# Modulated block: RWKV, gated-delta, GLA and short-convolution mixers with FFN

A Trainium2 kernel in Tile, and a series of changes to it. Each change is traced through the code, then its result is given.

The kernel normalises and modulates a context and an input sequence of 256 tokens, projects them with weights split into a high and a low part, and runs four kinds of sequence mixer before an output projection and an FFN. The list `ORDER` fixes the sequence of steps; the lower-case mixer steps `rw`, `gd` and `gl` work on the context (`s == 0`) and leave states in DRAM, and `RW`, `GD` and `GL` (`s == 1`) start from those states. Two streams, "a" for `rwkv` and "b" for `gdn` and `gla`, are interleaved: `in_parts` runs a step's `front`, then the pending `back` of the same stream, then `mid`, and leaves the new `back` in `rest[stream]`. Results go through `put_y`: into the DRAM tile `Y` until `YY0` creates `yH` and `yL`, and directly into those afterwards; a loop after the steps reloads what was stored. The tile framework places the waits between engines and hands a tag's slot from one tile to the next once the earlier tile's accesses are done.

## The inputs

The reference program's inputs, by name, type and shape:

~~~text
x: float32 [1, 256, 2048]
c: float32 [1, 2048]
ctx: float32 [1, 256, 2048]
c_ctx: float32 [2048]
ada_w: float32 [1, 2048, 12288]
ada_b: float32 [1, 12288]
norm1_g: float32 [1, 2048]
norm2_g: float32 [1, 2048]
w_in: float32 [1, 2048, 6848]
w_out: float32 [1, 2048, 2048]
gla_a_up: float32 [1, 2, 16, 256]
gla_a_b: float32 [1, 2, 256]
gla_norm_g: float32 [1, 128]
gdn_conv: float32 [1, 3, 1536]
gdn_a_log: float32 [1, 2, 4]
gdn_dt_bias: float32 [1, 2, 4]
gdn_norm_g: float32 [1, 128]
sc_conv: float32 [1, 3, 512]
rw_mu_rkv: float32 [1, 2, 1536]
rw_mu_wa: float32 [1, 2, 64]
rw_w0: float32 [1, 2, 512]
rw_w2: float32 [1, 2, 32, 512]
rw_a0: float32 [1, 2, 512]
rw_a2: float32 [1, 2, 32, 512]
rw_g2: float32 [1, 96, 512]
rw_kk: float32 [1, 512]
rw_ka: float32 [1, 512]
rw_rk: float32 [1, 8, 64]
rw_gn_w: float32 [1, 512]
rw_gn_b: float32 [1, 512]
ffn_w_gu: float32 [1, 2048, 11264]
ffn_w_down: float32 [1, 5632, 2048]
final_g: float32 [2048]
~~~

## The kernel

This version passes the check below. Parts that the changes do not touch are left out, as marked.

~~~python
import math
from contextlib import ExitStack
import numpy as np
import concourse.bass as bass
import concourse.tile as tile
from concourse import mybir
from concourse._compat import with_exitstack
F32 = mybir.dt.float32
F32R = mybir.dt.float32r
AF = mybir.ActivationFunctionType
ALU = mybir.AluOpType
PSUM = bass.MemoryType.PSUM
DRAM = bass.MemoryType.DRAM
P = 128
D = 2048
KT = D // P
T = 256
FFN = 5632
FT = FFN // P
EPS = 1e-6
GN_EPS = 64e-5
RW_S = math.exp(-0.5)
RW_M = 32.0 * RW_S
BIG = 1.0e30
NR, ND = 4, 1
OFF = dict(g_q=0, g_k=256, g_v=512, g_r=1024, g_lo=1536, d_q=1552, d_k=2064, d_v=2576, d_z=3088,
           d_a=3600, c_b=3616, c_c=4128, c_h=4640, r_r=5152, r_k=5664, r_v=6176, r_wa=6688, r_g=6720)
SMALLS = ((OFF["g_lo"], 32, 0), (OFF["d_a"], 32, 32), (OFF["r_wa"], 64, 64))
ORDER = ("rw0:-50 pd3 pd2:550 pd1 gd0:650 pg0 gd1 pg1:-150 XX0 rw1 gl0 gd3 rw3 gd2:500 gl1:400 "
         "rw2:-150 PD0 PR0:-200 XX1 GD0:-100 RW0:50 PR1 PD3 PD1:150 RW1 FF0:-100 PR2:350 PR3:-750 "
         "GD1 RW2 PD2:-1100 GD2:200 RW3 YY0:-450 GD3 PG1 PG0:-350 SC0:-250 GL0:50 GL1:-150 "
         "SC2:-3400 SC3:150 SC1").split()
LEVS = (16, 32, 64)
TILES = ([("small", 0)] + [(n, i) for n, k in (
    ("r_k", 4), ("r_v", 4), ("r_r", 4), ("d_k", 4), ("d_v", 4), ("d_q", 4), ("d_z", 4), ("g_k", 2), ("g_q", 2),
    ("g_v", 4), ("g_r", 4), ("r_g", 1), ("c_c", 4), ("c_h", 4), ("c_b", 4)) for i in range(k)])
TIDX = {t: i for i, t in enumerate(TILES)}
RUNS = [(n, NR) for n in ("r_k", "r_v")] + [(n, ND) for n in ("d_k", "d_v")]
EARLY = [(n, i) for n, k in RUNS for i in range(k)]
NE = len(EARLY) + 1
def _const_array():
    parts, off, n = [], {}, 0
    def add(name, a):
        nonlocal n
        off[name] = n
        parts.append(np.ascontiguousarray(a, dtype=np.float32))
        n += a.shape[1]
    i = np.arange(P)[:, None]
# ... lines 49 to 76 left out
CONSTS, COFF = _const_array()
NCONST = CONSTS.shape[1]
# ... lines 79 to 87 left out
POFF, NPAR = _param_layout()
def _pack_params(a):
    out = np.zeros((P, NPAR), np.float32)
    def put(name, v):
        v = np.asarray(v)
        cols = v.reshape(-1, P).T
        out[:, POFF[name]:POFF[name] + cols.shape[1]] = cols
    put("c", a["c"]); put("cc", a["c_ctx"])
    put("n1g", a["norm1_g"]); put("n2g", a["norm2_g"]); put("adab", a["ada_b"])
    put("mu", a["rw_mu_rkv"]); put("w0", a["rw_w0"]); put("a0", a["rw_a0"])
    put("kk", a["rw_kk"]); put("ka", a["rw_ka"]); put("rk", a["rw_rk"])
    put("gnw", a["rw_gn_w"]); put("gnb", a["rw_gn_b"])
    put("conv", a["gdn_conv"]); put("scconv", a["sc_conv"]); put("ab", a["gla_a_b"])
    put("glag", a["gla_norm_g"]); put("gdng", a["gdn_norm_g"])
    out[64:128, POFF["mus"]:POFF["mus"] + 2] = np.asarray(a["rw_mu_wa"]).reshape(2, 64).T
    out[32:40, POFF["dtb"]] = np.asarray(a["gdn_dt_bias"]).reshape(8)
    out[32:40, POFF["alog"]] = np.asarray(a["gdn_a_log"]).reshape(8)
    return out
def _pack_small(a):
    out = np.zeros((P, 3072), np.float32)
    out[64:96, :1024] = np.asarray(a["rw_w2"]).reshape(2, 32, 512).transpose(1, 0, 2).reshape(32, 1024)
    out[96:128, 1024:2048] = np.asarray(a["rw_a2"]).reshape(2, 32, 512).transpose(1, 0, 2).reshape(32, 1024)
    out[0:16, 2048:2560] = np.asarray(a["gla_a_up"]).reshape(2, 16, 256).transpose(1, 0, 2).reshape(16, 512)
    out[32:128, 2560:3072] = np.asarray(a["rw_g2"]).reshape(96, 512)
    return out
def _pack_w_in(w):
    def cols(n, i):
        if n == "small":
            return np.concatenate([w[:, c0:c0 + k] for c0, k, _ in SMALLS], 1)
        return w[:, OFF[n] + i * P:OFF[n] + (i + 1) * P]
    tiles = np.stack([cols(*t).reshape(KT, P, P).transpose(1, 0, 2) for t in TILES])
    early = np.concatenate([cols(*t).reshape(KT, P, P) for t in [("small", 0)] + EARLY], 2)
    return np.ascontiguousarray(tiles.reshape(len(TILES) * P, KT * P)), np.ascontiguousarray(early.reshape(KT * P, -1))
def _pack_ada(w):
    a = w.reshape(KT, P, 6, KT, P)
    first = a[:, :, 0:2].transpose(3, 1, 0, 2, 4).reshape(KT * P, KT * 2 * P)
    later = w[:, 2 * D:5 * D].reshape(KT, P, 3, 4, 4, P).transpose(2, 4, 0, 1, 3, 5).reshape(3 * 4 * KT * P, 512)
    last = w[:, 5 * D:].reshape(KT * P, 4, 512).transpose(1, 0, 2).reshape(4 * KT * P, 512)
    later = np.concatenate([later, last])
    return np.ascontiguousarray(first), np.ascontiguousarray(later)
def _pack_ffn(w_gu, w_down, w_out):
    gu = w_gu.reshape(KT, P, 2, FT, P).transpose(3, 2, 1, 0, 4).reshape(FT * 2 * P, KT * P)
    down = w_down.reshape(FT // 2, 2, P, 4, 512).transpose(3, 0, 2, 1, 4).reshape(4 * (FT // 2) * P, 1024)
    wo = w_out.reshape(KT, P, 4, 512).transpose(2, 0, 1, 3).reshape(4 * KT * P, 512)
    return tuple(np.ascontiguousarray(t) for t in (gu, down, wo))
@with_exitstack
def block_kernel(ctx: ExitStack, tc: tile.TileContext, x, cx, ada_first, ada_later, ada_b, w_in, w_early, w_out,
                 w_gu, w_down, final_g, consts, params, small, out):
    nc = tc.nc
    V, A, G, TE = nc.vector, nc.scalar, nc.gpsimd, nc.tensor
    cnt = [0]
    def nm(s):
        cnt[0] += 1
        return f"{s}_{cnt[0]}"
    sub = {}
    def mk(pool, shape, tag, bufs=None, dt=F32):
        pool = sub.get(tag[:3], pool) if pool is sub.get("mx") else pool
        return pool.tile(list(shape), dt, tag=tag, name=nm(tag), bufs=bufs)
    def act(o, i, f, scale=1.0, bias=0.0):
        return A.activation(o, i, f, bias=bias, scale=scale)
    def acopy(o, i, scale=None):
        if scale is None:
            A.activation(o, i, AF.Copy)
        else:
            A.activation(o, i, AF.Copy, scale=scale)
    def tt(o, a, b, op, e=None):
        (e or V).tensor_tensor(out=o, in0=a, in1=b, op=op)
    def ts(o, a, s1, op0, s2=None, op1=None, e=None):
        if s2 is None:
            (e or V).tensor_scalar(out=o, in0=a, scalar1=s1, scalar2=None, op0=op0)
        else:
            (e or V).tensor_scalar(out=o, in0=a, scalar1=s1, scalar2=s2, op0=op0, op1=op1)
    def stt(o, a, s, b, op0, op1, e=None):
        (e or V).scalar_tensor_tensor(out=o, in0=a, scalar=s, in1=b, op0=op0, op1=op1)
    def mm(o, l, r, start=True, stop=True):
        return TE.matmul(o, l, r, start=start, stop=stop)
    def bcast(ap, axis, n):
        a = ap.unsqueeze(axis)
        shp = list(a.shape)
        shp[axis] = n
        return a.to_broadcast(shp)
    MUL, ADD, SUB, MIN, MAX = ALU.mult, ALU.add, ALU.subtract, ALU.min, ALU.max
    keep = ctx.enter_context(tc.tile_pool(name="keep", bufs=1))
    dram = ctx.enter_context(tc.tile_pool(name="scr", bufs=1, space=DRAM))
    wpool = ctx.enter_context(tc.tile_pool(name="wpool", bufs=1))
# ... lines 173 to 183 left out
    def pc(name, i=0, n=1, lo=0, hi=P):
        return par[lo:hi, POFF[name] + i:POFF[name] + i + n]
# ... lines 186 to 189 left out
    def wraw():
        return mk(wp[0], [P, wp[1]], "wraw", wp[3])
    def split(raw, who, pool=None):
        n = 2 if pool else wp[2]
        h = mk(pool or wp[0], [P, wp[1]], "wh", n, F32R)
        l = mk(pool or wp[0], [P, wp[1]], "wl", n, F32R)
        n = 2 if wp[1] == 1024 else 1
        w = wp[1] // n
        for i in range(n):
            sl = slice(i * w, (i + 1) * w)
            acopy(h[:, sl], raw[:, sl])
            tt(l[:, sl], raw[:, sl], h.bitcast(F32)[:, sl], SUB, e=who)
        return h, l
    def logsig(o, zin, tmp, lo=0, hi=P, bias=0.0, badd=None):
# ... lines 204 to 208 left out
        else:
            ts(o, zin, badd, ADD, 0.0, MIN)
            tt(o, o, tmp, SUB)
    def rsqrt(o, i, scale, eps):
        act(o, i, AF.Ln, scale=scale, bias=cst[eps])
        act(o, o, AF.Exp, scale=-0.5)
    gate_dram = mk(dram, [1, D], "gated")
    def ada_pieces(ci, bank_of, tmp):
        st = {}
        def piece(j, kt):
# ... lines 219 to 226 left out
            for g in range(4):
                mm(ps[32 * g:32 * g + 32, j * P:(j + 1) * P], sc[:, kt, :], rv[:, g], kt == 0, kt == KT - 1)
        def finish():
            ps = st["ps"]
            row = wraw()
            if ci == 2:
                G.memset(row, 0.0)
                for g in range(4):
                    nc.sync.dma_start(row[32 * g:32 * g + 1, :], ada_b[0:1, ci * D + g * 512: ci * D + (g + 1) * 512])
                tt(row, ps, row, ADD)
                for g in range(4):
                    nc.sync.dma_start(gate_dram[0:1, g * 512:(g + 1) * 512], row[32 * g:32 * g + 1, :])
                return
            acopy(row, ps)
            pt = bank_of([P, 4, 4, 32])
            for b in range(4):
                TE.transpose(pt[:, b].rearrange("p a c -> p (a c)"), row[:, b * P:(b + 1) * P], ident)
            t = modB if ci == 3 else modA
            tt(t[:, 2, :].rearrange("p (g b) -> p g b", b=4), pt[:, :, :, 0].rearrange("p b g -> p g b"),
               pc("adab", ci * 16, 16).rearrange("p (g b) -> p g b", b=4), ADD)
            if ci == 4:
                stt(t[:, 2, :], t[:, 2, :], 1.0, pc("n2g", 0, 16), ADD, MUL)
        return [lambda j=j, kt=kt: piece(j, kt) for j in range(4) for kt in range(KT)] + [finish]
    def rstd_of(src, tmp, n):
        junk = mk(tmp, [P, D], "junk", 1)
        ss = mk(tmp, [P, 1], "ss", 2)
        A.activation(junk, src, AF.Square, accum_out=ss)
        rsqrt(ss, ss, 1.0 / n, "eps")
        return ss
    XR = {}
    zb = mk(keep, [P, P], "zb", dt=mybir.dt.bfloat16)
    V.memset(zb, 0.0)
    def open_bank(flat):
        n = flat.shape[-1]
        mm(flat, zb[:, :P], zb[:, 0:1].to_broadcast([P, n]), True, False)
        return lambda: mm(flat, zb[:, :P], zb[:, 0:1].to_broadcast([P, n]), False, True)
    mix = ExitStack()
    kp = mix.enter_context(tc.tile_pool(name="kp", bufs=1, reuse_waits="tile"))
    C = mk(kp, [P, NCONST - P], "consts")
    sw = mk(kp, [P, 3072], "sw")
    def cc(name, n=P):
        return C[:, COFF[name] - P:COFF[name] - P + n]
# ... lines 269 to 279 left out
        def __init__(self, pool, tag, shape, n):
            self.t = []
            for i in range(n):
                t = mk(pool, shape, f"{tag}{i}")
                G.memset(t, 0.0)
                self.t.append(t)
            self.i = 0
        def next(self):
            self.i += 1
            return self.t[self.i % len(self.t)]
    bd = [Ring(kp, f"bd{i}_", [P, 4, 2, 64], 1) for i in range(4)]
    nT = tc.tile_pool(name="nT", bufs=1, side="right")
# ... lines 292 to 296 left out
    hd = hand.enter_context(tc.tile_pool(name="hand", bufs=1, side="right", reuse_waits="tile"))
    sm0 = mk(hd, [P, T], "sm0")
    HAND = {}
    with ExitStack() as st:
        s0 = st.enter_context(tc.tile_pool(name="s0", bufs=1))
        ps0 = st.enter_context(tc.tile_pool(name="ps0", bufs=1, space=PSUM))
# ... lines 303 to 312 left out
        xnT = mk(s0, [P, KT, T], "xnT")
        def normed(src, q):
            xs = []
            for j in range(2):
# ... lines 317 to 322 left out
        def turn(xs, k2):
            pt = mk(ps0, [P, 2, T], "pt", 1)
            for kk in range(2):
                for j in range(2):
                    TE.transpose(pt[:, kk, j * P:(j + 1) * P],
                                 xs[j][:, (2 * k2 + kk) * P:(2 * k2 + kk + 1) * P], ident)
            return pt
        with tc.tile_pool(name="s1", bufs=1, reuse_waits="tile") as s1:
# ... lines 331 to 333 left out
        s2 = st.enter_context(tc.tile_pool(name="s2", bufs=1, reuse_waits="tile"))
# ... lines 335 to 399 left out
    def gate_bc(i, dst):
        nc.sync.dma_start(dst, gate_dram[i].partition_broadcast(P))
    def col_products(ps, wh, wl, a, first, last):
        both = [lambda: mm(ps, wh, a, first, last), lambda: mm(ps[:, 0], wl, a[:, 0], False, False)]
        for f in both[::-1] if last else both:
            f()
    def row_products(acc, aH, aL, wh, wl, first, last, j):
        ah, al = aH[:, j * P:(j + 1) * P], aL[:, j * P:(j + 1) * P]
        mm(acc[j], ah, wh, first, False)
        mm(acc[j], ah, wl, False, False)
        mm(acc[j], al, wh, False, last)
    Y = mk(dram, [16, P, T], "Yd")
    with mix:
# ... lines 413 to 415 left out
        def runsum(o, i, d, z):
            V.tensor_tensor_scan(out=o[:, ::1 - 2 * d], data0=z, data1=i[:, ::1 - 2 * d], initial=0.0,
                                 op0=MUL, op1=ADD)
# ... lines 419 to 427 left out
        SD = {}
        def put_state(key, t):
            SD[key] = mk(dram, [P, P], "sd_" + "_".join(map(str, key)))
            A.dma_start(SD[key], t)
        def get_state(key, tag):
            t = mk(mx, [P, P], tag, 2)
            nc.sync.dma_start(t, SD[key])
            return t
        pb = mix.enter_context(tc.tile_pool(name="pb", bufs=1, space=PSUM))
        mx = mix.enter_context(tc.tile_pool(name="mx", bufs=1, reuse_waits="tile"))
        sub["mx"] = mx
        cur = ["b"]
        def PB(shape, tag="e"):
            tag = tag if tag == "big" else tag + cur[0]
            return mk(pb, shape, tag, 2 if tag in ("big", "ea") else 1)
# ... lines 443 to 452 left out
        def load_nT():
# ... lines 454 to 462 left out
            H, L = [], []
            for kt in range(KT):
# ... lines 465 to 475 left out
                stt(l, n, b, h.bitcast(F32), ADD, SUB)
                H.append(h)
                L.append(l)
            return H, L
        feed = []
        def proj(nHL, which):
            r0 = TIDX[which] * P
            H, L = nHL
            ps = PB([P, T], "big")
            for hf in range(4):
                with tc.high_priority():
                    raw = wraw()
                    nc.sync.dma_start(raw, w_in[r0:r0 + P, hf * 512:(hf + 1) * 512])
                    wh, wl = split(raw, V)
                for f in feed[:2]:
                    f()
                del feed[:2]
                for k in range(4):
                    kt = hf * 4 + k
                    a, b = wh[:, k * P:(k + 1) * P], wl[:, k * P:(k + 1) * P]
                    mm(ps, a, H[kt], kt == 0, False)
                    mm(ps, a, L[kt], False, False)
                    mm(ps, b, H[kt], False, kt == KT - 1)
            return ps
        def pcol(nHL, name, i):
            return proj(nHL, (name, i))
        def t1(tag, bufs=1):
            return mk(mx, [P, T], tag, bufs)
        def spill(nHL, name, i, s=1):
            t = t1("xs", 2)
            acopy(t, pcol(nHL, name, i))
            dst = mk(dram, [P, T], f"xr{s}_{name}{i}")
            nc.sync.dma_start(dst, t)
            XR[s, name, i] = dst
        def fetch(name, i, tag, bufs=1, s=1):
            t = t1(tag, bufs)
            if (s, name, i) in XR:
                nc.sync.dma_start(t, XR[s, name, i])
            else:
                G.tensor_copy(t, HAND[name])
            return t
        def sigmoid(o):
            act(o, o, AF.Exp, scale=-1.0)
            act(o, o, AF.Ln, bias=cst["one"])
            act(o, o, AF.Exp, scale=-1.0)
        def silu_to(o, z, tag):
            tmp = t1(tag, 1)
            ts(tmp, z, -87.0, MAX)
            sigmoid(tmp)
            tt(o, z, tmp, MUL)
        def unit_groups(lowers):
            groups = {}
            for u, low in enumerate(lowers):
                groups.setdefault(low, []).append(u)
            return groups
        def small_inverses(nL, lowers):
            iv = "iv" + cur[0]
            groups = unit_groups(lowers)
            dq = mk(mx, [P, 4, 32], iv + "Q", 1)
            for q in range(4):
                sl = slice(32 * q, 32 * q + 32)
                acopy(dq[sl], nL[sl, :, sl])
            dg = mk(mx, [P, 4, 16], iv + "D", 1)
            ts(dg, dq[:, :, 0:16], even, MUL)
            stt(dg, dq[:, :, 16:32], odd, dg, MUL, ADD)
            dx = mk(mx, [P, 4, 15], iv + "d", 1)
            for low, us in groups.items():
                us_ = slice(us[0], us[-1] + 1)
                a, b = (dg[:, us_, 0:15], dg[:, us_, 14::-1]) if low else (dg[:, us_, 1:16], dg[:, us_, 15:0:-1])
                ts(dx[:, us_], b, lo8, MUL)
                stt(dx[:, us_], a, hi8, dx[:, us_], MUL, ADD)
            sel = mk(mx, [P, 4, 8, 15], iv + "R", 1)
            tt(sel, bcast(dx, 2, 8), row8.unsqueeze(1).unsqueeze(3).to_broadcast([P, 4, 8, 15]), MUL)
            pr = PB([P, 480])
            mm(pr, ones16, sel.rearrange("p u i j -> p (u i j)"))
            bc_ = mk(mx, [P, 4, 8, 15], iv + "C", 1)
            acopy(bc_.rearrange("p u i j -> p (u i j)"), pr)
            Xc = mk(mx, [P, 4, 16], iv + "Xc", 2)
            for low, us in groups.items():
                G.tensor_copy(Xc[:, us[0]:us[-1] + 1], bcast(id16 if low else id16r, 1, len(us)))
            w_ = mk(mx, [P, 4, 16], iv + "w", 1)
            for st in range(15):
                n = i = 15 - st
                e = bc_[:, :, st, 0:n] if i >= 8 else bc_[:, :, i, 14:14 - n:-1]
                tt(w_[:, :, 0:n], e, Xc[:, :, i:i + 1].to_broadcast([P, 4, n]), MUL)
                tt(Xc[:, :, 0:n], Xc[:, :, 0:n], w_[:, :, 0:n], ADD)
            return Xc
        def inverse(nL, Xc, levels, lowers, rhs=None, out=None, w=P):
            iv = "iv" + cur[0]
            idb = bcast(ident, 1, 4)
            X = mk(mx, [P, 4, P], iv + "X", 2)
# ... lines 567 to 572 left out
            XT = mk(mx, [P, 4, P], *nxt)
# ... lines 574 to 577 left out
            for b in levels:
# ... lines 579 to 600 left out
                W = mk(mx, [P, 4, P], iv + "W", 1)
# ... lines 602 to 606 left out
                if not last and (rhs is None or b != levels[-2]):
# ... lines 608 to 612 left out
                    XT = XTn
                acopy(Xn, px)
                X = Xn
            return X
        def smalls(sm):
            cur[0] = "b"
            smd = []
# ... lines 620 to 686 left out
            return dict(smd=smd, cum=cum, beta=beta, nb=nb, nbe=nbe, kes=kes, dec=dec)
        def rw_gates(p, d, sm):
            z = mk(mx, [P, 2, T], "rw_z", 1)
            for i, n in enumerate(("w0", "a0")):
# ... lines 691 to 697 left out
            return cu, z[:, 1]
        def shift(o, src, col_i, d):
            acopy(o, src, scale=om_mu[:, col_i:col_i + 1])
            mu = pc("mu", col_i)
            if d == 0:
                stt(o[:, 1:], src[:, :T - 1], mu, o[:, 1:], MUL, ADD)
            else:
                stt(o[:, :T - 1], src[:, 1:], mu, o[:, :T - 1], MUL, ADD)
        def c64(ap):
            return ap.rearrange("p (c t) -> p c t", t=64)
        def halves(dst, src, eng):
            for hh in range(2):
                sl = slice(64 * hh, 64 * hh + 64)
                if eng is A:
                    acopy(dst[sl, :, hh, :], src[sl])
                elif eng is G:
                    ts(dst[sl, :, hh, :], src[sl], 1.0, MUL, e=G)
                else:
                    V.tensor_copy(dst[sl, :, hh, :], src[sl])
        rest = dict(a=None, b=None)
        def in_parts(stream, front, mid, back):
            front()
            finish(stream)
            mid()
            rest[stream] = back
        def finish(stream):
            if rest[stream]:
                rest[stream]()
                rest[stream] = None
        yt, parked = [], []
        def put_y(i, y):
            if not yt:
                A.dma_start(Y[i], y)
                parked.append(i)
                return
            acopy(yt[0][i], y)
            tt(yt[1][i], y, yt[0][i].bitcast(F32), SUB)
        def rwkv(p, s, raw, sm):
            com = {}
            def front(d, v):
                cur[0] = "a"
                if d == 0:
                    com.update(raw())
                cu, a = rw_gates(p, d, sm)
                k = t1("rw_k")
                shift(k, com["k"], d * 12 + 4 + p, d)
                sq = t1("rw_sq")
                act(sq, k, AF.Square, scale=pc("kk", p))
                pn = PB([P, T])
                mm(pn, onesbd, sq)
                ri = sq
                rsqrt(ri, pn, 1.0, "eps")
                kk = t1("rw_kk")
                stt(kk, k, pc("kk", p), ri, MUL, MUL)
                km = ri
                ts(km, a, pc("ka", p), MUL, om_ka[:, p:p + 1], ADD, e=G)
# ... lines 754 to 765 left out
                KK, LM = bd[0].next(), bdLM.next()
                v.update(KK=KK, LM=LM)
                for hh in range(2):
                    sl = slice(64 * hh, 64 * hh + 64)
                    tt(KK[sl, :, hh, :], c64(kk)[sl], ep[sl, :, 1 - lo:65 - lo], MUL)
                BK = v["BK"] = mk(mx, [P, 4, 2, 64], "rw_BK", 1)
                stt(BK[:, :, 0, :], c64(akk), -1.0, c64(em), MUL, MUL)
                tt(BK[:, :, 1, :], c64(kp_), c64(em), MUL)
                pl = PB([P, 4, P])
                for c in range(4):
                    mm(pl[:, c], f2(KK[:, c]), f2(BK[:, c]))
                plv = pl.rearrange("p c (q j) -> p (c q) j", q=2)
                for hh in range(2):
                    sl = slice(64 * hh, 64 * hh + 64)
                    tt(LM[sl, :, :, hh, :].rearrange("p c q j -> p (c q) j"), plv[sl],
                       bcast(strict[d][sl], 1, 8), MUL)
                v["nL"] = LM[:, :, 0].rearrange("p c h j -> p c (h j)")
                v["Xc"] = small_inverses(v["nL"], [d == 0] * 4)
            def mid(d, v):
                cur[0] = "a"
                lo = 1 if d == 0 else 0
                KK, BK = v["KK"], v["BK"]
                NB, KB, VB = (r.next() for r in bd[1:])
                vv = t1("rw_v")
                shift(vv, com["v"], d * 12 + 8 + p, d)
                halves(NB, BK[:, :, 0, :], V)
                halves(KB, BK[:, :, 1, :], V)
                halves(VB, c64(vv), A)
                if s == 1:
                    r = t1("rw_r")
                    shift(r, com["r"], d * 12 + p, d)
                    IR = v["IR"] = mk(mx, [P, 4, 2, 64], "rw_IR", 1)
                    G.tensor_copy(IR[:, :, 0, :], bcast(istack, 1, 4))
                    tt(IR[:, :, 1, :], c64(r), v["ep"][:, :, lo:lo + 64], MUL)
                    rk = t1("rw_sq")
                    stt(rk, r, pc("rk", p), v["kp"], MUL, MUL)
                    pr = PB([P, T])
                    mm(pr, onesbd, rk)
                    if d == 0:
                        com["bonus"] = t1("rw_bonus")
                        tt(com["bonus"], pr, vv, MUL)
                    else:
                        tt(rk, pr, vv, MUL)
                        tt(com["bonus"], com["bonus"], rk, ADD, e=G)
                pv = PB([P, 4, P])
                for c in range(4):
                    TE.transpose(pv[:, c], f2(VB[:, c]), ident)
                v["vt"] = mk(mx, [P, 4, P], "rw_vt", 1)
                acopy(v["vt"], pv)
                pk = PB([P, 4, P])
                for c in range(4):
                    TE.transpose(pk[:, c], f2(KK[:, c]), ident)
                v["kt"] = mk(mx, [P, 4, P], "rw_kt", 1)
                acopy(v["kt"], pk)
                for t, tag in ((NB, "rw_na"), (KB, "rw_ka")):
                    pt, o = PB([P, 4, P]), mk(mx, [P, 4, P], tag, 1)
                    for c in range(4):
                        if s == 1:
                            mm(pt[:, c], f2(t[:, c]), f2(v["IR"][:, c]))
                        else:
                            TE.transpose(pt[:, c], f2(t[:, c]), ident)
                    if s == 1:
                        tt(o, pt, bcast(caus[d], 1, 4), MUL)
                    else:
                        for hh in range(2):
                            sl = slice(64 * hh, 64 * hh + 64)
                            acopy(o[sl, :, :64], pt[sl, :, sl])
                    v[tag] = o
            def back(d, v):
# ... lines 835 to 837 left out
                KH, EB = bdKh.next(), bdE.next()
                if s == 1 and d == 0:
                    com["y"] = t1("rw_y")
                F = mk(mx, [P, 4, P], "rw_F", 1)
# ... lines 842 to 857 left out
                if s == 1:
                    Q = mk(mx, [P, 4, 64], "rw_Q", 1)
                    tt(Q, pe[:, :, 64:P], v["IR"][:, :, 1, :], ADD)
                S = get_state(("rw", p, d), f"rw_S{d}") if s == 1 else None
                order = (0, 1, 2, 3) if d == 0 else (3, 2, 1, 0)
                yc = c64(com["y"]) if s == 1 else None
                for n, c in enumerate(order):
                    pc_ = PB([P, 64 + P], "l")
                    po, pS = pc_[:, :64], pc_[:, 64:]
                    if n < 3 or s == 0:
                        mm(pS, f2(KH[:, c]), vt[:, c], True, S is None)
                        if S is not None:
                            mm(pS, f2(EB[:, c]), S, False, True)
                    if s == 1:
                        mm(po, vt[:, c], Ah[:, c], True, False)
                        mm(po, S, Q[:, c], False, True)
                    if n < 3 or s == 0:
                        S = mk(mx, [P, P], f"rw_S{d}", 2)
                        ts(S, pS, v["dcol"][:, c:c + 1], MUL)
                    if s == 1 and d == 0:
                        acopy(yc[:, c], po)
                    elif s == 1:
                        tt(yc[:, c], yc[:, c], po, ADD)
                if s == 0:
                    put_state(("rw", p, d), S)
                elif d == 1:
                    finale()
            def finale():
                y = com["y"]
                pm = PB([P, T], "l")
                mm(pm, onesbd, y)
# ... lines 889 to 895 left out
                ts(y, y, pc("gnw", p), MUL, pc("gnb", p), ADD)
                tt(y, y, com["bonus"], ADD, e=G)
                pg = PB([P, T], "l")
                mm(pg, sw[:, 2560 + p * P:2560 + (p + 1) * P], com["g"])
                yo = t1("y_o", 2)
                tt(yo, y, pg, MUL)
                put_y(12 + p, yo)
            def f2(ap):
                return ap.rearrange("p a b -> p (a b)")
# ... lines 905 to 916 left out
        def gdn(h, s, raw, sm):
            com = {}
            lowers = [True, True, False, False]
            def cvs(ps, ti, tag):
                t = t1("gd_c", 1)
                conv(t, ps, [pc("conv", tap * 12 + ti * 4 + h) for tap in range(3)], s)
                o = t1(tag, 1)
                silu_to(o, t, "gd_silu")
                return o
            def l2(t, scale):
                sq = t1("gd_sq", 1)
                act(sq, t, AF.Square)
# ... lines 929 to 933 left out
                else:
                    stt(t, t, scale, sq, MUL, MUL)
            def decays():
                pbc = PB([P, 2, T])
                for d in range(2):
                    r = d * 4 + h
                    mm(pbc[:, d], ident[:, 32 + r:33 + r].to_broadcast([P, P]), sm["smd"][d])
                return pbc
            def front():
                cur[0] = "b"
                com.update(raw())
                k = cvs(com["k"], 1, "gd_k")
                v = cvs(com["v"], 2, "gd_v")
                l2(k, 1.0)
                tok = mk(mx, [P, 4, P], "gd_tok", 2)
                pt = PB([P, 4, P])
                for c in range(2):
                    TE.transpose(pt[:, c], k[:, c * P:(c + 1) * P], ident)
                    TE.transpose(pt[:, 2 + c], v[:, c * P:(c + 1) * P], ident)
                acopy(tok, pt)
                pk = PB([P, 2, P])
                for c in range(2):
                    sl = slice(c * P, (c + 1) * P)
                    mm(pk[:, c], k[:, sl], k[:, sl])
                kk = mk(mx, [P, 2, P], "gd_kk", 1)
                V.tensor_copy(kk, pk)
                pbc = decays()
                dl = mk(mx, [P, 4, P], "gd_dl", 2)
                for d in range(2):
                    for c in range(2):
                        cs = sm["cum"][:, d, h, c:c + 1]
                        V.scalar_tensor_tensor(out=dl[:, d * 2 + c], in0=pbc[:, d, c * P:(c + 1) * P], scalar=cs,
                                               in1=dlm[d], op0=SUB, op1=SUB)
                act(dl, dl, AF.Exp, scale=-1.0)
                for d in range(2):
                    for c in range(2):
                        u = d * 2 + c
                        stt(dl[:, u], kk[:, c], sm["nb"][:, d, h, c:c + 1], dl[:, u], MUL, MUL)
                com.update(kn=k, tok=tok, nL=dl, Xc=small_inverses(dl, lowers))
            def mid():
                cur[0] = "b"
                tok = com["tok"]
                R = com["R"] = mk(mx, [P, 4, 2, P], "gd_R", 1)
                for d in range(2):
                    for c in range(2):
                        u = d * 2 + c
                        ts(R[:, u, 0], tok[:, c], sm["kes"][:, d, h, c:c + 1], MUL, e=G)
                if s == 0:
                    return
                k = com["kn"]
                q = cvs(com["q"], 0, "gd_q")
                l2(q, P ** -0.5)
                pk = PB([P, 2, P])
                for c in range(2):
                    sl = slice(c * P, (c + 1) * P)
                    mm(pk[:, c], k[:, sl], q[:, sl])
                kq = mk(mx, [P, 2, P], "gd_kq", 1)
                V.tensor_copy(kq, pk)
                pbc = decays()
                for d in range(2):
                    for c in range(2):
                        cs = sm["cum"][:, d, h, c:c + 1]
                        stt(R[:, d * 2 + c, 1], pbc[:, d, c * P:(c + 1) * P], cs, atm[d], SUB, ADD)
                act(R[:, :, 1], R[:, :, 1], AF.Exp)
                qe = com["qe"] = mk(mx, [P, 2, T], "gd_qe", 1)
                act(qe, pbc, AF.Exp)
                tt(qe, qe, bcast(q, 1, 2), MUL, e=G)
                for d in range(2):
                    tt(R[:, 2 * d:2 * d + 2, 1], kq, R[:, 2 * d:2 * d + 2, 1], MUL)
            def back():
                cur[0] = "b"
                tok, R = com["tok"], com["R"]
                w = 2 * P if s == 1 else P
                X = inverse(com["nL"], com["Xc"], (16, 32, 64), lowers)
                Fb = mk(mx, [P, 4, 2, P], "gd_Fb", 1)
                Fg = mk(mx, [P, 4, 2, P], "gd_Fg", 1)
                EQ = mk(mx, [P, 4, 2, P], "gd_R", 1)
                for d in range(2):
                    pf = PB([P, 2, 2, P], "l")
                    for c in range(2):
                        u = d * 2 + c
                        mm(pf[:, c].rearrange("p a b -> p (a b)")[:, :w], X[:, u],
                           R[:, u].rearrange("p a b -> p (a b)")[:, :w])
                    for c in range(2):
                        u = d * 2 + c
                        src = pf[:, c].rearrange("p a b -> p (a b)")[:, :w]
                        acopy(Fb[:, u].rearrange("p a b -> p (a b)")[:, :w], src, scale=sm["beta"][:, d, h, c:c + 1])
                        ts(Fg[:, u].rearrange("p a b -> p (a b)")[:, :w], src, sm["nbe"][:, d, h, c:c + 1], MUL)
                    pe = PB([P, 2, 2, P])
                    for c in range(2):
                        u = d * 2 + c
                        mm(pe[:, c].rearrange("p a b -> p (a b)")[:, :w], tok[:, c],
                           Fg[:, u].rearrange("p a b -> p (a b)")[:, :w])
                    for c in range(2):
                        u = d * 2 + c
                        stt(EQ[:, u, 0], ident, sm["dec"][:, d, h, c:c + 1], pe[:, c, 0], MUL, ADD)
                        if s == 1:
                            tt(EQ[:, u, 1], pe[:, c, 1], com["qe"][:, d, c * P:(c + 1) * P], ADD)
                if s == 1:
                    y = mk(mx, [P, 2, P], "gd_y", 1)
                for d in range(2):
                    S = get_state(("gd", h, d), f"gd_S{d}") if s == 1 else None
                    for n, c in enumerate((0, 1) if d == 0 else (1, 0)):
# ... lines 1037 to 1039 left out
                        if go:
                            mm(pc_[:, 1], Fb[:, u, 0], tok[:, 2 + c], True, S is None)
                            if S is not None:
                                mm(pc_[:, 1], EQ[:, u, 0], S, False, True)
                        if s == 1:
                            mm(pc_[:, 0], tok[:, 2 + c], Fb[:, u, 1], True, False)
                            mm(pc_[:, 0], S, EQ[:, u, 1], False, True)
                        if go:
                            S = mk(mx, [P, P], f"gd_S{d}", 2)
# ... lines 1049 to 1070 left out
        def gla(p, s, raw, sm):
            cur[0] = "b"
            k, pvs = raw["k"], raw["v"]
            if s == 1:
# ... lines 1075 to 1084 left out
                QB, KI, KE, AB = bd
# ... lines 1086 to 1088 left out
                    TE.transpose(pt[:, c], v[:, c].rearrange("p a b -> p (a b)"), ident)
            else:
                v = mk(mx, [P, 2, 2, P], "gd_tok", 2)
                for hh in range(2):
                    acopy(v[:, :, hh, :], pvs[hh].rearrange("p (c t) -> p c t", t=P))
                pt = PB([P, 4, P])
                for c in range(2):
                    for hh in range(2):
                        TE.transpose(pt[:, c * 2 + hh], v[:, c, hh], ident)
            vt = mk(mx, [P, 4, P], "gd_vt", 1)
            V.tensor_copy(vt, pt)
            for d in range(2):
                pz = PB([P, T])
                w0 = 2048 + d * 256 + p * P
                mm(pz, sw[:, w0:w0 + P], sm["smd"][0])
                f, tmp = t1("gd_k"), t1("gd_silu")
                b = pc("ab", d * 2 + p)
                logsig(f, pz, tmp, bias=b, badd=b)
                cum = tmp
                runsum(cum, f, d, z64 if s == 1 else ones[:, 0:1].to_broadcast([P, T]))
                if s == 0:
                    e16 = mk(mx, [P, 1], "gd_e", 2)
                    ts(e16, cum[:, T - 1:T] if d == 0 else cum[:, 0:1], 1.0 / 16, MUL)
                    ke = f
                    act(ke, cum, AF.Exp, scale=-1.0 / 16, bias=e16)
                    tt(ke, ke, k, MUL)
                    pt = PB([P, 2, P])
# ... lines 1116 to 1118 left out
                    acopy(kt_[:, :2], pt)
                    pS = PB([P, 2, P])
                    for c in range(2):
                        mm(pS.rearrange("p a b -> p (a b)"), kt_[:, c],
                           vt[:, 2 * c:2 * c + 2].rearrange("p a b -> p (a b)"), c == 0, c == 1)
                    S = mk(mx, [P, P], f"gd_S{d}", 2)
                    for hh in range(2):
# ... lines 1126 to 1152 left out
                S = get_state(("gl", p, d), f"gd_S{d}")
                for n, c in enumerate((0, 1, 2, 3) if d == 0 else (3, 2, 1, 0)):
# ... lines 1155 to 1159 left out
                    if n < 3:
                        Sn = mk(mx, [P, P], f"gd_S{d}", 2)
                        stt(Sn, S, last[:, c:c + 1], pc_[:, 1], MUL, ADD)
                        S = Sn
# ... lines 1164 to 1183 left out
        def short_conv(t, nHL):
            cc_ = t1("xs", 2)
            acopy(cc_, pcol(nHL, "c_c", t))
            pr = t1("xs", 2)
            tt(pr, pcol(nHL, "c_h", t), cc_, MUL)
            o = cc_
            conv(o, pr, [pc("scconv", tap * 4 + t) for tap in range(3)], 1)
            yo = t1("sc_y", 2)
            tt(yo, pcol(nHL, "c_b", t), o, MUL)
            put_y(8 + t, yo)
        def rw(p, s):
            def raw():
                got = (dict(k=first["r_k"], v=first["r_v"]) if p + s == 0 else
                       dict(k=fetch("r_k", p, "rw_kraw", 2, s), v=fetch("r_v", p, "rw_vraw", 2, s)))
                if s == 1:
                    got.update(r=fetch("r_r", p, "rw_rraw", 1), g=rg)
                return got
            rwkv(p, s, raw, sms[s])
        def gd(h, s):
            def raw():
                got = (dict(k=first["d_k"], v=first["d_v"]) if h + s == 0 else
                       dict(k=fetch("d_k", h, "gd_rk", 1, s), v=fetch("d_v", h, "gd_rv", 1, s)))
                if s == 1:
                    got.update(q=fetch("d_q", h, "gd_rq"), z=lambda: fetch("d_z", h, "gd_rk"))
                return got
            gdn(h, s, raw, sms[s])
# ... lines 1210 to 1217 left out
        def park(names, s=1):
            for n, i in names:
                spill(nHL, n, i, s)
        rws = ExitStack()
        for key, name, stack in (("gd_", "gd", mix), ("ivb", "ivb", mix), ("iva", "iva", rws), ("rw_", "rw", rws)):
            sub[key] = stack.enter_context(tc.tile_pool(name=name, bufs=1, reuse_waits="tile"))
# ... lines 1224 to 1230 left out
        rings = rws.enter_context(tc.tile_pool(name="rings", bufs=1, reuse_waits="tile"))
# ... lines 1232 to 1238 left out
        for tok in ORDER:
            st, _, ofs = tok.partition(":")
            with tc.high_priority(offset=int(ofs)) if ofs else ExitStack():
# ... lines 1242 to 1259 left out
                        act(rg, rg, AF.Exp)
                elif low == "ff":
                    for f in feed:
                        f()
                    del feed[:]
                elif low == "sc":
                    short_conv(c, nHL)
                elif low == "yy":
                    finish("a")
                    rws.close()
                    yp = mix.enter_context(tc.tile_pool(name="yp", bufs=1, reuse_waits="tile"))
                    yH, yL = ([mk(yp, [P, T], f"y{n}{i}", 1, F32R) for i in range(16)] for n in "HL")
                    yt += [yH, yL]
                else:
                    dict(gd=gd, rw=rw, gl=gl)[low](c, s)
        finish("b")
        nscope.close()
        post = ctx.enter_context(tc.tile_pool(name="post", bufs=1, side="right", reuse_waits="tile"))
        h1 = mk(post, [P, 2, D], "h1")
        for j in range(2):
            nc.sync.dma_start(h1[:, j], x[j * P:(j + 1) * P, :])
        g2 = mk(yp, [P, D], "g2")
        gate_bc(0, g2)
        for i in parked:
            yr = mk(yp, [P, T], "yr", 3)
            nc.sync.dma_start(yr, Y[i])
            acopy(yH[i], yr)
            tt(yL[i], yr, yH[i].bitcast(F32), SUB)
        ss = [mk(yp, [P, 4], f"ss{j}", 1) for j in range(2)]
        order = (12, 13, 14, 15, 4, 5, 6, 7, 8, 9, 10, 11, 0, 1, 2, 3)
        def wout(b, kts, acc):
            for kt in kts:
                with tc.high_priority():
                    raw = wraw()
                    nc.sync.dma_start(raw, w_out[(b * KT + kt) * P:(b * KT + kt + 1) * P, :])
                    wh, wl = split(raw, V)
                for j in range(2):
                    row_products(acc, yH[kt], yL[kt], wh, wl, kt == order[0], kt == order[-1], j)
# ... lines 1298 to 1304 left out
        def accs(tag):
            return [PB([P, 512], tag) for _ in range(2)]
# ... lines 1307 to 1318 left out
        n2 = n2p.enter_context(tc.tile_pool(name="n2p", bufs=1, side="right", reuse_waits="tile"))
# ... lines 1320 to 1342 left out
    narrow, wide = wp[:], [ctx.enter_context(tc.tile_pool(name="wpool2", bufs=1, reuse_waits="tile")), 1024, 2, 4]
    ps2 = ctx.enter_context(tc.tile_pool(name="ps2", bufs=1, space=PSUM, reuse_waits="tile"))
    p3 = ctx.enter_context(tc.tile_pool(name="p3", bufs=1, reuse_waits="tile"))
# ... lines 1346 to 1388 left out
    p5 = ctx.enter_context(tc.tile_pool(name="p5", bufs=1, side="right", reuse_waits="tile"))
# ... lines 1390 to 1449 left out
def kernel(**inputs):
# ... lines 1451 to 1454 left out
    aps = [nc.dram_tensor("in_" + k, v.shape, mybir.dt.from_np(v.dtype), kind="ExternalInput").ap()
           for k, v in arrays.items()]
    o = nc.dram_tensor("out_0", (T, D), F32, kind="ExternalOutput").ap()
# ... lines 1458 to 1462 left out
~~~

## The check

Each version is built for the chip and then run in the instruction-level simulator with its race detector on. The run must end, and the outputs must be finite and agree with the reference within bounds. A version can fail by a data race (a PSUM bank conflict among them), a semaphore race, a deadlock, NaN or inf, wrong values, a read of memory that it has not written, or a refusal by the build. The simulator fills memory that was never written with NaN and refuses most reads of bytes that still belong to an earlier tile. Tile gives a tile its slot at its first write; tiles of one tag take their slots in the order in which the code first writes them, while other ready work may be reordered; a deadlock over slots is found when the kernel is built.

## Change 1, to the kernel above

~~~diff
--- before.py
+++ after.py
@@ -724,11 +724,10 @@
             if rest[stream]:
                 rest[stream]()
                 rest[stream] = None
-        yt, parked = [], []
+        yt = []
         def put_y(i, y):
             if not yt:
                 A.dma_start(Y[i], y)
-                parked.append(i)
                 return
             acopy(yt[0][i], y)
             tt(yt[1][i], y, yt[0][i].bitcast(F32), SUB)
@@ -1018,7 +1017,7 @@
                         u = d * 2 + c
                         src = pf[:, c].rearrange("p a b -> p (a b)")[:, :w]
                         acopy(Fb[:, u].rearrange("p a b -> p (a b)")[:, :w], src, scale=sm["beta"][:, d, h, c:c + 1])
-                        ts(Fg[:, u].rearrange("p a b -> p (a b)")[:, :w], src, sm["nbe"][:, d, h, c:c + 1], MUL)
+                        acopy(Fg[:, u].rearrange("p a b -> p (a b)")[:, :w], src, scale=sm["nbe"][:, d, h, c:c + 1])
                     pe = PB([P, 2, 2, P])
                     for c in range(2):
                         u = d * 2 + c
@@ -1095,7 +1094,7 @@
                 for c in range(2):
                     for hh in range(2):
                         TE.transpose(pt[:, c * 2 + hh], v[:, c, hh], ident)
-            vt = mk(mx, [P, 4, P], "gd_vt", 1)
+            vt = mk(mx, [P, 4, P], "gd_kq", 1)
             V.tensor_copy(vt, pt)
             for d in range(2):
                 pz = PB([P, T])
@@ -1266,6 +1265,7 @@
                     short_conv(c, nHL)
                 elif low == "yy":
                     finish("a")
+                    finish("b")
                     rws.close()
                     yp = mix.enter_context(tc.tile_pool(name="yp", bufs=1, reuse_waits="tile"))
                     yH, yL = ([mk(yp, [P, T], f"y{n}{i}", 1, F32R) for i in range(16)] for n in "HL")
@@ -1280,7 +1280,7 @@
             nc.sync.dma_start(h1[:, j], x[j * P:(j + 1) * P, :])
         g2 = mk(yp, [P, D], "g2")
         gate_bc(0, g2)
-        for i in parked:
+        for i in (12, 13, 14, 15, 4, 5, 6):
             yr = mk(yp, [P, T], "yr", 3)
             nc.sync.dma_start(yr, Y[i])
             acopy(yH[i], yr)
~~~

The change replaces the `parked` list with fixed indices, adds `finish("b")` at the `YY0` step, computes `Fg` with `acopy`, and moves the `vt` of `gla` to tag `gd_kq`. Two things are to be checked: whether every `Y[i]` in the fixed list is written by `put_y` before `yt` is filled, and whether the single `gd_kq` slot serves `vt` and `kq` without overlapping lifetimes.

`put_y` stores to `Y[i]` only while `yt` is empty, and `yt += [yH, yL]` runs at `YY0`. The mixer steps with `s == 1` ahead of it are `GD0` to `GD2` and `RW0` to `RW3`. `in_parts` leaves each `back` in `rest[stream]`, so the last parts of `RW3` and `GD2` are pending there. `finish("a")` and `finish("b")` run both before `yt` is filled, and `finish` clears the entry, so `GD3` repeats nothing. `rwkv` stores at `12 + p`; `short_conv` owns `8 + t`, and the `GL` and `SC` steps come later; the `put_y` of `gdn` is in lines left out, and 4, 5 and 6 in the list stand for the three `GD` steps. Seven stores match seven reloads.

The `gd_kq` slot has the size of the larger tile, [P, 4, P]. `kq` is written and last read inside `mid`, only for `s == 1`; `vt` is written and read inside one call of `gla`. First writes follow `gl0`, `gl1`, `GD0` to `GD3`, `GL0`, `GL1`, and the previous tile's reads always stand earlier. `Fg` is scaled by the same column of `sm["nbe"]`, one value per partition.

Verdict: it passes the check.

Result: the version passed the check.

## Change 2, on top of change 1

~~~diff
--- before.py
+++ after.py
@@ -872,7 +872,7 @@
                         mm(po, S, Q[:, c], False, True)
                     if n < 3 or s == 0:
                         S = mk(mx, [P, P], f"rw_S{d}", 2)
-                        ts(S, pS, v["dcol"][:, c:c + 1], MUL)
+                        acopy(S, pS, scale=v["dcol"][:, c:c + 1])
                     if s == 1 and d == 0:
                         acopy(yc[:, c], po)
                     elif s == 1:
@@ -954,8 +954,9 @@
                 for c in range(2):
                     sl = slice(c * P, (c + 1) * P)
                     mm(pk[:, c], k[:, sl], k[:, sl])
-                kk = mk(mx, [P, 2, P], "gd_kk", 1)
-                V.tensor_copy(kk, pk)
+                kq = mk(mx, [P, 4, P], "gd_kq", 1)
+                kk = kq[:, 0:2]
+                acopy(kk, pk)
                 pbc = decays()
                 dl = mk(mx, [P, 4, P], "gd_dl", 2)
                 for d in range(2):
@@ -1017,7 +1018,7 @@
                         u = d * 2 + c
                         src = pf[:, c].rearrange("p a b -> p (a b)")[:, :w]
                         acopy(Fb[:, u].rearrange("p a b -> p (a b)")[:, :w], src, scale=sm["beta"][:, d, h, c:c + 1])
-                        acopy(Fg[:, u].rearrange("p a b -> p (a b)")[:, :w], src, scale=sm["nbe"][:, d, h, c:c + 1])
+                        ts(Fg[:, u].rearrange("p a b -> p (a b)")[:, :w], src, sm["nbe"][:, d, h, c:c + 1], MUL)
                     pe = PB([P, 2, 2, P])
                     for c in range(2):
                         u = d * 2 + c
@@ -1094,7 +1095,7 @@
                 for c in range(2):
                     for hh in range(2):
                         TE.transpose(pt[:, c * 2 + hh], v[:, c, hh], ident)
-            vt = mk(mx, [P, 4, P], "gd_kq", 1)
+            vt = mk(mx, [P, 4, P], "gd_vt", 1)
             V.tensor_copy(vt, pt)
             for d in range(2):
                 pz = PB([P, T])
~~~

The change scales `S` in `rwkv` with `acopy`, puts `kk` in the first half of a `gd_kq` tile, and returns `Fg` to `ts` and `vt` to `gd_vt`. Two things are to be checked: whether the last read of `kk` in `front` precedes the write of the `kq` of `mid` into the one `gd_kq` slot, and whether `acopy` applies `v["dcol"]` per partition as `ts` did.

In `front`, `acopy(kk, pk)` fills `kq[:, 0:2]`, and the only reads of `kk` are the four `stt(dl[:, u], kk[:, c], ...)` below it. `in_parts` calls `front()`, `finish(stream)` and `mid()` in that order, and the `kq` of `mid` is a second tile of tag `gd_kq`, first written by `V.tensor_copy(kq, pk)`. The four reads therefore stand ahead of that write, and the slot changes hands when they are done. The last read of the second tile is `tt(R[:, 2 * d:2 * d + 2, 1], kq, ...)`, still in `mid`, so a deferred `back` does not keep the slot from the next `front`. `vt` lies in `gd_vt`, outside this chain, and `kq[:, 2:4]` of `front` is never read.

`acopy` with a scale issues `A.activation(o, i, AF.Copy, scale=scale)`. The Trainium skill's page "ScalarE: Activation LUTs" allows a [128, 1] operand as the scale, applied to every input element per partition. `v["dcol"][:, c:c + 1]` is such a column, so `S` receives the product that `ts` formed, in the same two `rw_S` slots.

Verdict: it passes the check.

Result: the version passed the check.

## Change 3, on top of change 1

~~~diff
--- before.py
+++ after.py
@@ -1017,7 +1017,7 @@
                         u = d * 2 + c
                         src = pf[:, c].rearrange("p a b -> p (a b)")[:, :w]
                         acopy(Fb[:, u].rearrange("p a b -> p (a b)")[:, :w], src, scale=sm["beta"][:, d, h, c:c + 1])
-                        acopy(Fg[:, u].rearrange("p a b -> p (a b)")[:, :w], src, scale=sm["nbe"][:, d, h, c:c + 1])
+                        ts(Fg[:, u].rearrange("p a b -> p (a b)")[:, :w], src, sm["nbe"][:, d, h, c:c + 1], MUL)
                     pe = PB([P, 2, 2, P])
                     for c in range(2):
                         u = d * 2 + c
@@ -1094,7 +1094,7 @@
                 for c in range(2):
                     for hh in range(2):
                         TE.transpose(pt[:, c * 2 + hh], v[:, c, hh], ident)
-            vt = mk(mx, [P, 4, P], "gd_kq", 1)
+            vt = mk(mx, [P, 4, P], "gd_vt", 1)
             V.tensor_copy(vt, pt)
             for d in range(2):
                 pz = PB([P, T])
@@ -1265,7 +1265,6 @@
                     short_conv(c, nHL)
                 elif low == "yy":
                     finish("a")
-                    finish("b")
                     rws.close()
                     yp = mix.enter_context(tc.tile_pool(name="yp", bufs=1, reuse_waits="tile"))
                     yH, yL = ([mk(yp, [P, T], f"y{n}{i}", 1, F32R) for i in range(16)] for n in "HL")
~~~

The change returns `Fg` to `ts` and `vt` to tag `gd_vt`, and removes `finish("b")` from the `YY0` step while the reload loop keeps its fixed indices. Two things are to be checked: whether `gd_vt` and `gd_kq` each get a slot whose tiles are released in time, and whether each `Y[i]` the loop reads, `Y[6]` included, has been written by `put_y`.

`vt` of tag `gd_vt` is written by `V.tensor_copy(vt, pt)` and read inside the same call of `gla`; `kq` of tag `gd_kq` is written and last read inside `mid`. Each tag has one slot, and every earlier tile's reads stand before the next first write, so both are released in time.

`in_parts` puts the `back` of `GD2` into `rest["b"]`, and between `GD2` and `YY0` only `RW3` runs, on stream "a". At `YY0`, `finish("a")` leaves that entry alone, and `yt += [yH, yL]` follows. `GD3` then calls `front()` and `finish("b")`; only here does the `back` of `GD2` run. Its result, block 6, meets a filled `yt`, so it goes to `yH[6]` and `yL[6]`, and `A.dma_start(Y[i], y)` is not reached.

Stored are 12 to 15, 4 and 5: six blocks. The list `(12, 13, 14, 15, 4, 5, 6)` makes seven trips. On the seventh, `nc.sync.dma_start(yr, Y[i])` reads the whole of `Y[6]`, which nothing wrote, and the next lines would overwrite the good `yH[6]` and `yL[6]` with it.

Verdict: it produces NaN or inf.

Result: the version produced NaN or inf.

~~~text
NonfiniteError: Yd_221_1405 has 32768 nan elements, 100%
~~~

## Change 4, to the kernel above

~~~diff
--- before.py
+++ after.py
@@ -487,9 +487,9 @@
                     raw = wraw()
                     nc.sync.dma_start(raw, w_in[r0:r0 + P, hf * 512:(hf + 1) * 512])
                     wh, wl = split(raw, V)
-                for f in feed[:2]:
+                for f in feed[:1]:
                     f()
-                del feed[:2]
+                del feed[:1]
                 for k in range(4):
                     kt = hf * 4 + k
                     a, b = wh[:, k * P:(k + 1) * P], wl[:, k * P:(k + 1) * P]
@@ -728,7 +728,6 @@
         def put_y(i, y):
             if not yt:
                 A.dma_start(Y[i], y)
-                parked.append(i)
                 return
             acopy(yt[0][i], y)
             tt(yt[1][i], y, yt[0][i].bitcast(F32), SUB)
@@ -1266,6 +1265,7 @@
                     short_conv(c, nHL)
                 elif low == "yy":
                     finish("a")
+                    finish("b")
                     rws.close()
                     yp = mix.enter_context(tc.tile_pool(name="yp", bufs=1, reuse_waits="tile"))
                     yH, yL = ([mk(yp, [P, T], f"y{n}{i}", 1, F32R) for i in range(16)] for n in "HL")
@@ -1280,7 +1280,7 @@
             nc.sync.dma_start(h1[:, j], x[j * P:(j + 1) * P, :])
         g2 = mk(yp, [P, D], "g2")
         gate_bc(0, g2)
-        for i in parked:
+        for i in (12, 13, 14, 15, 4, 5, 6):
             yr = mk(yp, [P, T], "yr", 3)
             nc.sync.dma_start(yr, Y[i])
             acopy(yH[i], yr)
~~~

The change runs one `feed` entry per quarter of `proj`, stops filling `parked`, adds `finish("b")` at the `YY0` step, and reloads `Y` from a fixed index list. Two things are to be checked: whether the fixed list equals the set of indices that `put_y` stores to `Y` before `yt` is filled, and whether the `feed` entries left over all complete at `FF0` before their results are used.

The branch `if not yt:` in `put_y` still issues `A.dma_start(Y[i], y)`; only the bookkeeping in `parked` is gone, and the reload loop no longer reads it. Ahead of `YY0` stand `RW0` to `RW3`, which store at `12 + p`, and `GD0` to `GD2`. `GD1` and `GD2` run the `back` of the step before them; the `back` of `GD2` is pending in `rest["b"]`, and the new `finish("b")` runs it before `yt += [yH, yL]`. All `GL` and `SC` steps and `GD3` come afterwards and write to `yt`. The stored set is 12, 13, 14, 15, 4, 5, 6, exactly the list, so every reload reads a written block and none overwrites a result kept in `yH`.

Each quarter of `proj` runs `feed[:1]` and deletes that one entry, so none is lost or run twice. `FF0` calls all that remain in list order and then clears the list; the `finish` of a `ci` stands behind its 64 pieces, so `st["ps"]` is complete when it is read. `gate_dram` is next read by `gate_bc(0, g2)`, after the whole `ORDER` loop.

Verdict: it passes the check.

Result: the version passed the check.

## Change 5, to the kernel above

~~~diff
--- before.py
+++ after.py
@@ -955,8 +955,9 @@
                 for c in range(2):
                     sl = slice(c * P, (c + 1) * P)
                     mm(pk[:, c], k[:, sl], k[:, sl])
-                kk = mk(mx, [P, 2, P], "gd_kk", 1)
-                V.tensor_copy(kk, pk)
+                kq = mk(mx, [P, 4, P], "gd_kq", 1)
+                kk = kq[:, 0:2]
+                acopy(kk, pk)
                 pbc = decays()
                 dl = mk(mx, [P, 4, P], "gd_dl", 2)
                 for d in range(2):
@@ -969,7 +970,7 @@
                     for c in range(2):
                         u = d * 2 + c
                         stt(dl[:, u], kk[:, c], sm["nb"][:, d, h, c:c + 1], dl[:, u], MUL, MUL)
-                com.update(kn=k, tok=tok, nL=dl, Xc=small_inverses(dl, lowers))
+                com.update(kq=kq, kn=k, tok=tok, nL=dl, Xc=small_inverses(dl, lowers))
             def mid():
                 cur[0] = "b"
                 tok = com["tok"]
~~~

The change places `kk` in the first half of a four-block `gd_kq` tile, fills it with `acopy`, and stores that tile in `com`. Two things are to be checked: whether nothing reads the tile of `front` after `mid` writes its own `kq` into the single `gd_kq` slot, and whether every element of the tile that is read lies in the `kq[:, 0:2]` that `acopy` writes.

The tile of `front` is written by `acopy(kk, pk)` and read by the four `stt(dl[:, u], kk[:, c], ...)`, all before `front` ends. `com.update(kq=kq, ...)` only stores a Python reference; the kernel above had no key `kq` in `com`, so no unchanged line can look it up. `mid` makes its own `kq` and names that one in `V.tensor_copy(kq, pk)` and in the two `tt` at its end. `in_parts` calls `front()` first and `mid()` last, so the reads of the first tile precede the first write of the second. A slot is released by a tile's accesses, which the dictionary entry does not extend. The second tile is done inside `mid`, so the next `front` can take the slot although a `back` is still pending.

`kq` has shape [P, 4, P], and `kk = kq[:, 0:2]` covers two blocks. `pk` is [P, 2, P], so `acopy` writes both in full on all 128 partitions. The reads use `kk[:, c]` with `c` 0 and 1. `kq[:, 2:4]` stays unwritten and unread, and a plain Copy on the scalar engine carries the same fp32 values.

Verdict: it passes the check.

Result: the version passed the check.

## Change 6, on top of change 1

~~~diff
--- before.py
+++ after.py
@@ -27,9 +27,9 @@
            d_a=3600, c_b=3616, c_c=4128, c_h=4640, r_r=5152, r_k=5664, r_v=6176, r_wa=6688, r_g=6720)
 SMALLS = ((OFF["g_lo"], 32, 0), (OFF["d_a"], 32, 32), (OFF["r_wa"], 64, 64))
 ORDER = ("rw0:-50 pd3 pd2:550 pd1 gd0:650 pg0 gd1 pg1:-150 XX0 rw1 gl0 gd3 rw3 gd2:500 gl1:400 "
-         "rw2:-150 PD0 PR0:-200 XX1 GD0:-100 RW0:50 PR1 PD3 PD1:150 RW1 FF0:-100 PR2:350 PR3:-750 "
+         "rw2:-150 PD0 PR0:-200 XX1 GD0:-100 RW0:50 PR1 PD3 PD1:150 RW1 PR2:350 PR3:-750 "
          "GD1 RW2 PD2:-1100 GD2:200 RW3 YY0:-450 GD3 PG1 PG0:-350 SC0:-250 GL0:50 GL1:-150 "
-         "SC2:-3400 SC3:150 SC1").split()
+         "SC2:-3400 SC3:150 SC1 FF0").split()
 LEVS = (16, 32, 64)
 TILES = ([("small", 0)] + [(n, i) for n, k in (
     ("r_k", 4), ("r_v", 4), ("r_r", 4), ("d_k", 4), ("d_v", 4), ("d_q", 4), ("d_z", 4), ("g_k", 2), ("g_q", 2),
@@ -121,9 +121,7 @@
 def _pack_ada(w):
     a = w.reshape(KT, P, 6, KT, P)
     first = a[:, :, 0:2].transpose(3, 1, 0, 2, 4).reshape(KT * P, KT * 2 * P)
-    later = w[:, 2 * D:5 * D].reshape(KT, P, 3, 4, 4, P).transpose(2, 4, 0, 1, 3, 5).reshape(3 * 4 * KT * P, 512)
-    last = w[:, 5 * D:].reshape(KT * P, 4, 512).transpose(1, 0, 2).reshape(4 * KT * P, 512)
-    later = np.concatenate([later, last])
+    later = w[:, 2 * D:].reshape(KT * P, 16, 512).transpose(1, 0, 2).reshape(16 * KT * P, 512)
     return np.ascontiguousarray(first), np.ascontiguousarray(later)
 def _pack_ffn(w_gu, w_down, w_out):
     gu = w_gu.reshape(KT, P, 2, FT, P).transpose(3, 2, 1, 0, 4).reshape(FT * 2 * P, KT * P)
@@ -1017,7 +1015,7 @@
                         u = d * 2 + c
                         src = pf[:, c].rearrange("p a b -> p (a b)")[:, :w]
                         acopy(Fb[:, u].rearrange("p a b -> p (a b)")[:, :w], src, scale=sm["beta"][:, d, h, c:c + 1])
-                        acopy(Fg[:, u].rearrange("p a b -> p (a b)")[:, :w], src, scale=sm["nbe"][:, d, h, c:c + 1])
+                        ts(Fg[:, u].rearrange("p a b -> p (a b)")[:, :w], src, sm["nbe"][:, d, h, c:c + 1], MUL)
                     pe = PB([P, 2, 2, P])
                     for c in range(2):
                         u = d * 2 + c
@@ -1094,7 +1092,7 @@
                 for c in range(2):
                     for hh in range(2):
                         TE.transpose(pt[:, c * 2 + hh], v[:, c, hh], ident)
-            vt = mk(mx, [P, 4, P], "gd_kq", 1)
+            vt = mk(mx, [P, 4, P], "gd_vt", 1)
             V.tensor_copy(vt, pt)
             for d in range(2):
                 pz = PB([P, T])
~~~

The change moves `FF0` to the end of `ORDER`, packs all of `later` in contiguous 512-column blocks, and returns `Fg` to `ts` and `vt` to `gd_vt`. Two things are to be checked: whether the `feed` entries find their tiles and finish before their results are read, and whether the columns that `piece` loads for each `j` and `g` match the layout `finish` expects in `ps`.

`proj` keeps taking two `feed` entries per quarter, in list order, and none is left at the final `FF0` after `SC1`. The scope `mix` is still open there, each `finish` follows its 64 pieces, and `gate_bc(0, g2)` comes after the loop. `Fg` and `vt` only return to `ts` and to a slot of their own. The moved step holds.

`piece` adds `rv[:, g]` into `ps[32 * g:32 * g + 32, j * P:(j + 1) * P]`, and `finish` gives row `32 * g` the bias of columns `g * 512` onward. So entry (g, j) must be columns `g * 512 + j * 128` of the chunk. In the version it starts from, `transpose(2, 4, 0, 1, 3, 5)` puts `j` in the row block and `g` among the 512 columns, which gives exactly that.

`reshape(KT * P, 16, 512)` makes row block `j` the contiguous columns from `j * 512`, so `rv[:, g]` is now `j * 512 + g * 128`. For g = 0, j = 1 that is column 512 instead of 128. Only the four blocks with g equal to j are right; twelve of sixteen are swapped in each of the chunks 2, 3 and 4. The gate and the second modulation are finite but permuted, and the output is wrong.

Verdict: it gives wrong values.

Result: the version gave wrong values.

~~~text
output 0 (1, 256, 2048): relative error 4.353e-01 (under 2e-2 is asked for); farthest at (0, 57, 193): 2.5435354709625244 for -2.143470048904419
~~~
